# A change to a kernel

A Trainium2 kernel in Tile for eight cores. Each change is traced through the code before it is run; then its result is given, and at the end why.

## The inputs

From the reference program:

~~~python
D_MODEL = 2048
BATCH = 1
SEQ = 512
DEPTH = 1
DEC_BATCH = 1
DEC_SEQ = 1024
PAST_LEN = 128
HEAD_DIM = 64
N_HEADS_A = 16
N_KV_HEADS_A = 4
GROUP_A = N_HEADS_A // N_KV_HEADS_A
WINDOW = 128
BLOCK = 128
N_HEADS_B = 8
D_A = N_HEADS_A * HEAD_DIM
D_KV_A = N_KV_HEADS_A * HEAD_DIM
D_B = N_HEADS_B * 2 * HEAD_DIM
D_MIX = D_A + D_B
SPLIT_WIDTHS = [D_A, D_KV_A, D_KV_A, D_A, D_B, D_B, D_B, D_B]
D_IN_PROJ = sum(SPLIT_WIDTHS)
SPLIT_POINTS = [int(c) for c in np.cumsum(SPLIT_WIDTHS)[:-1]]
NUM_BUCKETS = 32
MAX_DISTANCE = 128
EPS = 1e-6
kernel_name = "hymba_swa_sink_diffattn_t5bias_encoder"
_drawn_inputs = setup_float32
def setup_float32(seed: int = 0) -> dict:
    key = jax.random.key(0)
    ks = jax.random.split(key, 13)
    f32 = jnp.float32
    return {
        "x_prompt": jax.random.normal(ks[0], (BATCH, SEQ, D_MODEL), f32),
        "x_sample": jax.random.normal(ks[1], (DEC_BATCH, DEC_SEQ, D_MODEL), f32),
        "norm_g": 1.0 + 0.05 * jax.random.normal(ks[2], (DEPTH, D_MODEL), f32),
        "w_in": jax.random.normal(ks[3], (DEPTH, D_MODEL, D_IN_PROJ), f32) * D_MODEL ** -0.5,
        "w_out": jax.random.normal(ks[4], (DEPTH, D_MIX, D_MODEL), f32) * D_MIX ** -0.5,
        "sink": 0.5 * jax.random.normal(ks[5], (DEPTH, N_HEADS_A), f32),
        "lambda_q1": 0.1 * jax.random.normal(ks[6], (DEPTH, HEAD_DIM), f32),
        "lambda_k1": 0.1 * jax.random.normal(ks[7], (DEPTH, HEAD_DIM), f32),
        "lambda_q2": 0.1 * jax.random.normal(ks[8], (DEPTH, HEAD_DIM), f32),
        "lambda_k2": 0.1 * jax.random.normal(ks[9], (DEPTH, HEAD_DIM), f32),
        "subln_g": 1.0 + 0.05 * jax.random.normal(ks[10], (DEPTH, 2 * HEAD_DIM), f32),
        "rel_bias": 0.1 * jax.random.normal(ks[11], (NUM_BUCKETS, N_HEADS_A + N_HEADS_B), f32),
        "final_g": 1.0 + 0.05 * jax.random.normal(ks[12], (D_MODEL,), f32),
    }
def setup_float32(seed=0):
    import zlib
    import numpy as np
    out = dict(_drawn_inputs(seed))
    spreads = {}
    factors = {'sink': 8.0, 'lambda_q1': 6.483, 'lambda_k2': 8.0, 'subln_g': 3.083}
    for name, (base, spread) in spreads.items():
        noise = np.random.default_rng([zlib.crc32(name.encode()), seed]).standard_normal(out[name].shape)
        drawn = base * np.exp(spread * noise) if base else spread * noise
        out[name] = __import__('jax').numpy.asarray(drawn.astype(out[name].dtype))
    for name, factor in factors.items():
        out[name] = (out[name] * factor).astype(out[name].dtype)
    return out
def setup_inputs():
    return {k: jnp.asarray(v).astype(jnp.bfloat16) for k, v in setup_float32(0).items()}
~~~

## The kernel

This version passes the check below.

~~~python
import numpy as np
import ml_dtypes
from concourse import bass, mybir
from concourse.libnrt import PhysicalAddress, get_dma_mask_from_physical, logical_to_physical_core_id
BF = mybir.dt.bfloat16
F32 = mybir.dt.float32
ACTF = mybir.ActivationFunctionType
OP = mybir.AluOpType
AX = mybir.AxisListType
GROUPS = [list(range(8))]
D = 2048
EPS = 1e-6
KB_ = 1024
L_MIN, L_MAX = 1e-20, 1e20
B_MIN, B_MAX = 2e-9, 5e8
def input_shard_spec():
    return {}
def _bucket(rel):
    n = abs(rel)
    if n < 8:
        b = n
    else:
        b = 15
        for lo, hi, v in ((8, 12, 8), (12, 16, 9), (16, 23, 10), (23, 32, 11), (32, 46, 12), (46, 64, 13), (64, 91, 14)):
            if lo <= n < hi:
                b = v
    return b + (16 if rel > 0 else 0)
def _consts():
    oh = np.zeros((32, 512), np.float32)
    mask = np.ones((3, 512), np.float32)
    for i in range(511):
        rel = 255 - i
        oh[_bucket(rel), i] = 1.0
        if abs(rel) > 128:
            mask[0:2, i] = 0.0
    ident = np.eye(128, dtype=np.float32)
    anti = ident[::-1].copy()
    pair = (np.arange(128)[:, None] % 32 == np.arange(128)[None, :] % 32).astype(np.float32) / D
    bf = ml_dtypes.bfloat16
    ohr = np.zeros_like(oh)
    ohr[:, :511] = oh[:, 510::-1]
    amask = np.zeros((3, 512), np.float32)
    amask[mask == 0] = -1e30
    amask[:, :511] = amask[:, 510::-1]
    return oh.astype(bf), mask, ident.astype(bf), anti.astype(bf), pair, ohr.astype(bf), amask
def kernel(tc, ins, outs):
    nc = tc.nc
    oh_np, mask_np, ident_np, anti_np, pair_np, ohr_np, amask_np = _consts()
    c_oh = nc.inline_tensor(oh_np, name="c_oh")
    c_mask = nc.inline_tensor(mask_np, name="c_mask")
    c_id = nc.inline_tensor(ident_np, name="c_id")
    c_anti = nc.inline_tensor(anti_np, name="c_anti")
    c_pair = nc.inline_tensor(pair_np, name="c_pair")
    w_in = ins["w_in"][0]
    w_out = ins["w_out"][0]
    xs = ins["x_sample"][0]
    xp = ins["x_prompt"][0]
    c_ohr = nc.inline_tensor(ohr_np, name="c_ohr")
    c_amask = nc.inline_tensor(amask_np, name="c_amask")
    u_dram = nc.dram_tensor("u_scratch", [3, 512], BF)
    u2_dram = nc.dram_tensor("u2_scratch", [3, 512], BF)
    pidS = nc.sync.partition_id()
    pidV = nc.vector.partition_id()
    pidA = nc.scalar.partition_id()
    with (
        tc.sbuf_pool(name="map", bufs=1) as mp,
        tc.sbuf_pool(name="keep", bufs=1) as kp,
        tc.sbuf_pool(name="work", bufs=2) as wk,
        tc.psum_pool(name="psum", bufs=1) as ps,
    ):
        def mtile(shape, dt, name, off):
            return mp.tile(shape, dt, name=name, offset=off)
        xT = [mtile([128, 8, 8, 128], BF, f"xT{b}", b * 16 * KB_) for b in range(3)]
        Wt = mtile([128, 16, 384], BF, "Wt", 48 * KB_)
        Wg = mtile([128, 16, 448], BF, "Wg", 60 * KB_)
        xown = [mtile([128, 2, 1024], BF, f"xown{b}", (112 + 4 * b) * KB_) for b in range(3)]
        mine = [mtile([128, 8, 128], BF, f"mine{b}", (108, 110, 116)[b] * KB_) for b in range(3)]
        kvg = [mtile([128, 8, 4, 64], BF, "kvg0", 100 * KB_), mtile([128, 8, 4, 64], BF, "kvg1", 104 * KB_),
               kp.tile([128, 8, 4, 64], BF, name="kvg2")]
        WO_OFF = [0, 4, 8, 12, 116, 120, 124, 16, 20, 24, 28, 48, 52, 56, 32, 36]
        man = tc.manual_schedule(engines={mybir.EngineType.PE, mybir.EngineType.Pool, mybir.EngineType.DVE, mybir.EngineType.Activation, mybir.EngineType.SP})
        man.__enter__()
        xsrc = [xs[0:512], xs[512:1024], xp]
        par = pidS % 2
        x2_first = []
        def load_x(b):
            rows = bass.ds((pidS // 2) * 128, 128)
            x2_first[:] = [nc.sync.dma_start(out=xown[b][:, 0, :], in_=xsrc[b][rows, bass.ds(par * 1024, 1024)])]
            nc.sync.dma_start(out=xown[b][:, 1, :], in_=xsrc[b][rows, bass.ds((1 - par) * 1024, 1024)])
        load_x(0)
        ident = kp.tile([128, 128], BF, name="ident")
        nc.scalar.dma_start(out=ident[:], in_=c_id[:, :])
        grow = kp.tile([8, 128], BF, name="grow")
        nc.sync.dma_start(out=grow[:], in_=ins["norm_g"][0].rearrange("(k p) -> k p", p=128)[bass.ds(par * 8, 8), :])
        w_k = w_in.rearrange("(k p) c -> p k c", p=128)
        def load_w(k0, k1, q=nc.sync):
            sl = slice(k0, k1)
            o = []
            pid = pidS if q is nc.sync else pidA
            own = lambda c0: bass.ds(pid * 128 + c0, 128)
            kv = bass.ds((pid // 2) * 64 + (pid % 2) * 256 + 1024, 64)
            for dst, src in ((Wt[:, sl, 0:128], own(2560)), (Wt[:, sl, 128:256], own(3584)), (Wt[:, sl, 256:384], own(0)),
                             (Wg[:, sl, 0:128], own(1536)), (Wg[:, sl, 128:256], own(4608)), (Wg[:, sl, 256:384], own(5632)),
                             (Wg[:, sl, 384:448], kv)):
                o.append(q.dma_start(out=dst, in_=w_k[:, sl, src]))
            return o
        load_w(0, 4)
        oh = mtile([32, 512], BF, "oh", 76 * KB_)
        nc.sync.dma_start(out=oh[:], in_=c_oh[:, :])
        mask = mtile([3, 512], F32, "mask", 77 * KB_)
        nc.sync.dma_start(out=mask[:], in_=c_mask[:, :])
        anti = kp.tile([128, 128], BF, name="anti")
        nc.sync.dma_start(out=anti[:], in_=c_anti[:, :])
        rb = kp.tile([32, 3], BF, name="rb")
        nc.sync.dma_start(out=rb[:, 0:2], in_=ins["rel_bias"][:, bass.ds(pidS * 2, 2)])
        nc.sync.dma_start(out=rb[:, 2:3], in_=ins["rel_bias"][:, bass.ds(pidS + 16, 1)])
        w_after = load_w(8, 12)
        load_w(4, 6)
        load_x(1)
        load_w(6, 8)
        load_w(12, 14)
        bcon = kp.tile([128, 4], BF, name="bcon")
        lam4 = kp.tile([128, 4, 64], BF, name="lam4")
        subr = kp.tile([128, 128], BF, name="subr")
        pair = kp.tile([128, 128], F32, name="pair")
        def small_consts():
            first = nc.sync.dma_start(out=bcon[:, 0:1], in_=ins["rel_bias"][15:16, bass.ds(pidS + 16, 1)].partition_broadcast(128))
            nc.sync.dma_start(out=bcon[:, 1:2], in_=ins["rel_bias"][31:32, bass.ds(pidS + 16, 1)].partition_broadcast(128))
            nc.sync.dma_start(out=bcon[:, 2:4], in_=ins["sink"][0:1, bass.ds(pidS * 2, 2)].partition_broadcast(128))
            nc.sync.dma_start(out=subr[:], in_=ins["subln_g"][0:1, :].partition_broadcast(128))
            for i, n in enumerate(("lambda_q1", "lambda_k1", "lambda_q2", "lambda_k2")):
                nc.sync.dma_start(out=lam4[:, i, :], in_=ins[n][0:1, :].partition_broadcast(128))
            nc.sync.dma_start(out=pair[:], in_=c_pair[:, :])
            return first
        wz = mtile([128, 512], BF, "wz", 120 * KB_)
        nc.vector.memset(wz[:], 0.0)
        warm = kp.tile([128, 8], F32, name="warm")
        nc.vector.memset(warm[:, bass.ds((pidV // 2) * 2, 1)], 0.0)
        neghalf = kp.tile([128, 1], F32, name="neghalf")
        nc.vector.memset(neghalf[:], -0.5)
        obs = [kp.tile([128, 129], F32, name=f"ob{i}") for i in range(3)]
        for i in range(3):
            nc.vector.memset(obs[i][:, 128:129], (128 * EPS) ** 0.5)
        gT = kp.tile([128, 8], F32, name="gT")
        pg = ps.tile([128, 8], BF, name="pg", tag="tp")
        nc.tensor.transpose(pg[:], grow[:], ident[0:8, 0:8])
        nc.vector.tensor_copy(gT[:], pg[:])
        def warm_up(n, nm):
            dz = ps.tile([128, 512], F32, name=f"dz{nm}", tag="pv")
            for _ in range(n):
                nc.tensor.matmul(dz[:], lhsT=wz[:, 0:128], rhs=wz[:], start=True, stop=True)
        warm_up(7, 0)
        mas = [kp.tile([128, 8, 2, 32], BF, name=f"ma{u}") for u in range(6)]
        cm1 = tc.collective(replica_groups=GROUPS, shared_outs=[t[:] for t in xT] + [t[:] for t in mas[:3]] + [t[:] for t in kvg], sems=14)
        cc1 = cm1.__enter__()
        def hold(inst, until, why):
            tc.add_manual_dep(inst, until.name, mybir.DependencyInfo(mybir.DependencyClass.Sync, mybir.DependencyReason.DATA), reason=why)
        def prep_stats(b):
            x2 = xown[b]
            junk = mtile([128, 1024], BF, f"junkA{b}", 124 * KB_)
            junk2 = mtile([128, 1024], BF, f"junkB{b}", 126 * KB_)
            ss = wk.tile([128, 2], F32, name=f"ss{b}", tag="ssx")
            nc.scalar.activation(junk[:], x2[:, 1, :], ACTF.Square, scale=D ** -0.5, accum_out=ss[:, 0:1])
            nc.vector.tensor_tensor_reduce(out=junk2[:], in0=x2[:, 0, :], in1=x2[:, 0, :], scale=1.0 / D, scalar=0.0,
                                           op0=OP.mult, op1=OP.add, accum_out=ss[:, 1:2])
            ms = wk.tile([128, 1], F32, name=f"ms{b}", tag="msx")
            nc.vector.tensor_scalar(ms[:], ss[:, 0:1], ss[:, 1:2], EPS, OP.add, OP.add)
            rr = wk.tile([128, 1], F32, name=f"rr{b}", tag="rrx")
            nc.gpsimd.tensor_tensor(rr[:], ms[:], neghalf[:], OP.pow)
            nc.vector.tensor_scalar(x2[:, 0, :], x2[:, 0, :], rr[:], None, OP.mult)
        def prep_tr(b, qs=(0, 1)):
            x2 = xown[b]
            for q in qs:
                pt = ps.tile([128, 4, 128], BF, name=f"pt{b}{q}", tag="st" if b == 0 else "tp", bufs=2 if b == 0 else 1)
                for k in range(4):
                    kk = 4 * q + k
                    nc.tensor.transpose(pt[:, k, :], x2[:, 0, kk * 128:kk * 128 + 128], ident[:])
                cuts = (0, 1, 2, 4) if b == 0 and q == 0 else (0, 4)
                for k0, k1 in zip(cuts, cuts[1:]):
                    kk, st_ = 4 * q + k0, k1 - k0
                    ev = nc.vector.tensor_tensor(mine[b][:, kk:kk + st_, :], pt[:, k0:k0 + st_, :],
                                                 gT[:, kk:kk + st_].unsqueeze(2).broadcast_to([128, st_, 128]), OP.mult)
                if b == 0 and q == 1:
                    hold(w_after[0].ins, ev.ins, "weights behind the first gather")
                if b == 2:
                    gather(b, ((4 * q, 4 * q + 4, 2 * b + 1 + q),))
        def gather(b, pieces, after=None):
            incs = []
            for lo, hi, q in pieces:
                incs.append(cc1.remote_dma_broadcast_einops(xT[b][:, :, lo:hi, :], mine[b][:, lo:hi, :], remote_sem=cc1.sems[q],
                                                            repeat="R p k f -> S p R k f"))
                if after is not None:
                    hold(cc1.triggers[-1].ins, after.ins, "second half behind the weights")
            for (lo, hi, q), inc in zip(pieces, incs):
                cc1.wait_inc(cc1.sems[q], inc, acquire=[xT[b][:, :, lo:hi, :]])
        prep_stats(0)
        prep_tr(0)
        gather(0, ((0, 1, 13), (1, 2, 0), (2, 4, 1)))
        warm_up(5, 1)
        E = kp.tile([128, 3, 384], BF, name="E")
        Hk = kp.tile([128, 3, 384], BF, name="Hk")
        ok3 = kp.tile([3, 1], F32, name="ok3")
        okp = kp.tile([128, 1], F32, name="okp")
        allok = kp.tile([128, 8, 1], F32, name="allok")
        flag = kp.tile([1, 1], mybir.dt.int32, name="flag")
        lall = kp.tile([128, 12, 4], F32, name="lall")
        ones = kp.tile([128, 1], F32, name="ones")
        def in_range(out, v, lo, hi, nm, a=None):
            p, f = v.shape[0], v.free_size()
            if a is None:
                a = wk.tile([p, f], F32, name=f"ra{nm}", tag=f"ra{nm}", bufs=1)
            nc.vector.tensor_scalar(a[:], v, lo, None, OP.is_ge)
            nc.vector.scalar_tensor_tensor(a[:], v, hi, a[:], OP.is_le, OP.mult)
            nc.vector.tensor_reduce(out, a[:], AX.X, OP.min)
        def u_table():
            pu = ps.tile([3, 512], F32, name="pu", tag="tp")
            nc.tensor.matmul(pu[:], lhsT=rb[:], rhs=oh[:], start=True, stop=True)
            uf = mtile([3, 512], F32, "uf", 79 * KB_)
            nc.scalar.activation(uf[:], pu[:], ACTF.Exp)
            in_range(ok3[:], uf[:], B_MIN, B_MAX, "u", mtile([3, 512], F32, "rau", 82 * KB_))
            ub = mtile([3, 512], BF, "ub", 81 * KB_)
            nc.vector.tensor_tensor(ub[:], uf[:], mask[:], OP.mult)
            nc.gpsimd.dma_start(out=u_dram[:, :], in_=ub[:])
        def hk_load():
            for h in range(3):
                base = u_dram[h:h + 1, 0:384]
                src = bass.AP(tensor=base.tensor, offset=base.offset, ap=[[1, 128], [1, 384]])
                nc.gpsimd.dma_start(out=Hk[:, h, :], in_=src)
        def e_table(h):
            if True:
                pe = ps.tile([128, 384], F32, name=f"pe{h}", tag="tp")
                nc.tensor.matmul(pe[:], lhsT=anti[:], rhs=Hk[:, h, :], start=True, stop=True)
                nc.vector.tensor_copy(E[:, h, :], pe[:])
        SEQ = [(0, 1024), (1024, 512)]
        qA = kp.tile([128, 1536], BF, name="qA")
        qB = kp.tile([128, 1536], BF, name="qB")
        kB = kp.tile([128, 1536], BF, name="kB")
        kA = kp.tile([128, 1536], BF, name="kA")
        vv = kp.tile([128, 12, 194], BF, name="vv")
        g2 = kp.tile([128, 12, 256], BF, name="g2")
        nc.gpsimd.memset(vv[:, :, 64:65], 1.0)
        nc.gpsimd.memset(vv[:, :, 193:194], 1.0)
        SLOT = {"qB": 0, "kB": 128, "qA": 256}
        QK = {"qA": qA, "qB": qB, "kB": kB}
        KORD = [0, 1, 2, 3, 8, 9, 10, 11, 4, 5, 6, 7, 12, 13, 14, 15]
        def mm_T(acc, b, nm, k):
            nc.tensor.matmul(acc, lhsT=Wt[:, k, SLOT[nm]:SLOT[nm] + 128], rhs=xT[b][:, k // 8:8:2, k % 8, :], start=(k == KORD[0]), stop=(k == KORD[-1]))
        def mm_tok(acc, b, i, k, c0=0, c1=448):
            nc.tensor.matmul(acc, lhsT=xT[b][:, 2 * i + k // 8, k % 8, :], rhs=Wg[:, k, c0:c1], start=(k == KORD[0]), stop=(k == KORD[-1]))
        def ev_T(acc, b, nm):
            nc.scalar.copy(QK[nm][:, b * 512:b * 512 + 512], acc)
        def ev_gate(t):
            nc.gpsimd.tensor_tensor(g2[:, t, 128:256], g2[:, t, 128:256], sub4[:], OP.mult)
        def ev_tok(acc, b, i, gate=True):
            t = b * 4 + i
            th = wk.tile([128, 2, 128], F32, name=f"th{t}", tag="th", bufs=2)
            gsrc = bass.AP(tensor=acc.tensor, offset=acc.offset, ap=[acc.ap[0], [256, 2], [1, 128]])
            nc.scalar.activation(th[:], gsrc, ACTF.Tanh, scale=0.5)
            nc.vector.scalar_tensor_tensor(g2[:, t, :].rearrange("p (s c) -> p s c", s=2), th[:], 1.0, gsrc, OP.add, OP.mult)
            if gate:
                ev_gate(t)
            nc.vector.tensor_copy(vv[:, t, 65:193], acc[:, 128:256])
        def kv_send(b, srcs):
            kvm = wk.tile([128, 4, 64], BF, name=f"kvm{b}", tag="kvm", bufs=2)
            for dst, src in srcs:
                nc.vector.tensor_copy(kvm[:, dst, :], src)
            inc = cc1.remote_dma_broadcast_einops(kvg[b][:], kvm[:], remote_sem=cc1.sems[10 + b], repeat="R p t d -> S p R t d")
            cc1.wait_inc(cc1.sems[10 + b], inc, acquire=[kvg[b][:]])
        KD = {}
        def kv_recv(b):
            sl = (pidV // 2) * 2
            kd = wk.tile([128, 4, 2, 64], BF, name=f"kd{b}", tag="kd", bufs=1)
            nc.vector.tensor_copy(kd[:], kvg[b][:, bass.ds(sl, 1), :, :].rearrange("p r t d -> p (r t) d").unsqueeze(2).broadcast_to([128, 4, 2, 64]))
            nc.vector.tensor_copy(vv[:, 4 * b:4 * b + 4, 0:64], kvg[b][:, bass.ds(sl + 1, 1), :, :].rearrange("p r t d -> p (r t) d"))
            KD[b] = kd
        def tr_k(b):
            kd = KD[b]
            pk = ps.tile([128, 4, 128], BF, name=f"pk{b}", tag="tp")
            for i in range(4):
                nc.tensor.transpose(pk[:, i, :], kd[:, i, :, :].rearrange("p a d -> p (a d)"), ident[:])
            nc.vector.tensor_copy(kA[:, b * 512:b * 512 + 512], pk[:].rearrange("p t c -> p (t c)"))
        PB = {}
        PBOFF = [76, 80, 84, 88, 92, 96, 100, 112]
        def b_scores(s, kb, q0):
            t0, n = SEQ[s]
            nb = n // 128
            if q0 == 0:
                if s == 1:
                    PB[s, kb] = mtile([128, 2, 512], BF, f"PBp{kb}", (104 + 2 * kb) * KB_)
                else:
                    PB[s, kb] = mtile([128, 2, 1024], BF, f"PBs{kb}", PBOFF[kb] * KB_)
            pb = PB[s, kb]
            if True:
                st = ps.tile([128, 2, 512], F32, name=f"stB{s}{kb}{q0}", tag="st", bufs=2)
                for c in range(2):
                    nc.tensor.matmul(st[:, c, :], lhsT=kB[64 * c:64 * c + 64, t0 + kb * 128:t0 + kb * 128 + 128],
                                     rhs=qB[64 * c:64 * c + 64, t0 + q0:t0 + q0 + 512], start=True, stop=True)
                a, z = q0 // 128, q0 // 128 + 4
                segs = [(a, min(z, kb - 1), bconf[:, 1:2]), (max(a, kb - 1), min(z, kb + 2), None), (max(a, kb + 2), z, bconf[:, 0:1])]
                for lo, hi, bias in segs:
                    if lo >= hi:
                        continue
                    o = pb[:, :, lo * 128:hi * 128]
                    i_ = st[:, :, lo * 128 - q0:hi * 128 - q0]
                    if bias is None:
                        nc.scalar.activation(o, i_, ACTF.Exp, scale=0.125)
                        j0 = (lo - kb + 1) * 128
                        w = (hi - lo) * 128
                        nc.vector.tensor_tensor(o, o, E[:, 2:3, j0:j0 + w].broadcast_to([128, 2, w]), OP.mult)
                    else:
                        nc.scalar.activation(o, i_, ACTF.Exp, scale=0.125, bias=bias)
        PA = {}
        def a_scores(s, kb):
            t0, n = SEQ[s]
            nb = n // 128
            lo, hi = max(0, kb - 1), min(nb, kb + 2)
            w = (hi - lo) * 128
            j0 = (lo - kb + 1) * 128
            st = ps.tile([128, 2, 512], F32, name=f"stA{s}{kb}", tag="st", bufs=2)
            for h in range(2):
                nc.tensor.matmul(st[:, h, 0:w], lhsT=kA[64 * h:64 * h + 64, t0 + kb * 128:t0 + kb * 128 + 128],
                                 rhs=qA[64 * h:64 * h + 64, t0 + lo * 128:t0 + hi * 128], start=True, stop=True)
            pa = wk.tile([128, 2, 384], BF, name=f"PA{s}{kb}", tag="PA", bufs=8)
            PA[s, kb] = (pa, lo)
            nc.scalar.activation(pa[:, :, 0:w], st[:, :, 0:w], ACTF.Exp, scale=0.125)
            nc.vector.tensor_tensor(pa[:, :, 0:w], pa[:, :, 0:w], E[:, 0:2, j0:j0 + w], OP.mult)
        def new_mT(u):
            return wk.tile([128, 8, 2, 32], BF, name=f"mT{u}", tag="mT", bufs=3)
        MX = {}
        def pv_block(s, qb, tag="pv"):
            t0, n = SEQ[s]
            nb = n // 128
            t = t0 // 128 + qb
            nbuf = 1 if tag == "pv" else 2
            if tag == "st":
                pv = ps.tile([128, 2, 512], F32, name=f"pv{t}", tag=tag, bufs=2)[:, 0, :]
            else:
                pv = ps.tile([128, 512], F32, name=f"pv{t}", tag=tag, bufs=nbuf)
            kbs = list(range(max(0, qb - 1), min(nb, qb + 2)))
            for h in range(2):
                for kb in kbs:
                    pa, lo = PA[s, kb]
                    j = (qb - lo) * 128
                    nc.tensor.matmul(pv[:, 129 * h:129 * h + 65], lhsT=pa[:, h, j:j + 128], rhs=vv[:, t0 // 128 + kb, 0:65],
                                     start=(kb == kbs[0]), stop=(kb == kbs[-1]))
            for c in range(2):
                for kb in range(nb):
                    nc.tensor.matmul(pv[:, 194 + 129 * c:323 + 129 * c], lhsT=PB[s, kb][:, c, qb * 128:qb * 128 + 128],
                                     rhs=vv[:, t0 // 128 + kb, 65:194], start=(kb == 0), stop=(kb == nb - 1))
            nc.vector.tensor_tensor(lall[:, t, :], pv[:, 64:452:129], es4[:], OP.add)
            pv_tail(t, pv)
        def pv_tail(t, pv):
            rc = wk.tile([128, 4], F32, name=f"rc{t}", tag="rc", bufs=4)
            nc.vector.reciprocal(rc[:], lall[:, t, :])
            nc.vector.tensor_tensor(rc[:], rc[:], mul4[:], OP.mult)
            t1 = wk.tile([128, 128], F32, name=f"t1{t}", tag="t1")
            nc.scalar.activation(t1[:], pv[:, 194:322], ACTF.Copy, scale=rc[:, 2:3])
            ob = obs[t % 3]
            nc.vector.scalar_tensor_tensor(ob[:, 0:128], pv[:, 323:451], rc[:, 3:4], t1[:], OP.mult, OP.add)
            mx = wk.tile([128, 256], BF, name=f"mx{t}", tag="mx")
            for h in range(2):
                nc.vector.scalar_tensor_tensor(mx[:, 64 * h:64 * h + 64], pv[:, 129 * h:129 * h + 64], rc[:, h:h + 1],
                                               g2[:, t, 64 * h:64 * h + 64], OP.mult, OP.mult)
            oj = wk.tile([128, 129], BF, name=f"oj{t}", tag="oj")
            sB = wk.tile([128, 1], F32, name=f"sB{t}", tag="sB", bufs=4)
            nc.scalar.activation(oj[:], ob[:], ACTF.Square, scale=128 ** -0.5, accum_out=sB[:])
            rB = wk.tile([128, 1], F32, name=f"rB{t}", tag="rB", bufs=4)
            nc.gpsimd.tensor_tensor(rB[:], sB[:], neghalf[:], OP.pow)
            MX[t] = (mx, ob, rB)
        def mix_b(t):
            mx, ob, rB = MX[t]
            nc.vector.scalar_tensor_tensor(mx[:, 128:256], ob[:, 0:128], rB[:], g2[:, t, 128:256], OP.mult, OP.mult)
        def tr_m(t, mT, mixed=False):
            if not mixed:
                mix_b(t)
            mx = MX[t][0]
            pm = ps.tile([128, 2, 128], BF, name=f"pm{t}", tag="tp")
            for a in range(2):
                nc.tensor.transpose(pm[:, a, :], mx[:, 128 * a:128 * a + 128], ident[:])
            qi = t % 2
            nc.vector.tensor_copy(mT[:, 4 * qi:4 * qi + 4, :, :].rearrange("p s a t -> p a s t"),
                                  pm[:].rearrange("p a (s t) -> p a s t", s=4))
        def a2a(u, mT):
            cc, sem = (cc1, 7 + u) if u < 3 and not CC2 else (CC2[-1], 6 + u)
            inc = cc.remote_dma_broadcast_einops(mas[u][:], mT[:], remote_sem=cc.sems[sem], rearrange="R p S a t -> S p R a t")
            cc.wait_inc(cc.sems[sem], inc, acquire=[mas[u][:]])
        CC2 = []
        accs = []
        accs.append(ps.tile([128, 512], F32, name="ip0", tag="mm", bufs=2))
        accs.append(ps.tile([128, 512], F32, name="ip1", tag="mm", bufs=2))
        s0 = ps.tile([128, 2, 512], F32, name="ip2", tag="st", bufs=2)
        s1 = ps.tile([128, 2, 512], F32, name="ip3", tag="st", bufs=2)
        a6 = ps.tile([128, 512], F32, name="ip6", tag="pv")
        views = [accs[0][:], accs[1][:], s0[:, 0, :], s0[:, 1, :], s1[:, 0, :], s1[:, 1, :], a6[:]]
        for j, k in enumerate(KORD):
            for i, nm in enumerate(("qB", "kB", "qA")):
                mm_T(views[i], 0, nm, k)
            for i in range(4):
                mm_tok(views[3 + i][:, 0:448], 0, i, k)
            if j == 0:
                u_table()
                gather(0, ((4, 8, 2),), w_after[4])
            if j == 7:
                prep_stats(1)
                w_last = load_w(14, 16, nc.scalar)
            if j == 9:
                prep_tr(1, (0,))
            if j == 10:
                prep_tr(1, (1,))
                gather(1, ((0, 4, 3), (4, 8, 4)), w_last[3])
                hold(small_consts().ins, cc1.triggers[-1].ins, "small loads behind the second gather")
                load_x(2)
                hk_load()
        fgb = kp.tile([128, 512], BF, name="fgb")
        xres = kp.tile([128, 6, 512], BF, name="xres")
        def out_consts():
            for j in range(4):
                hs = slice(32 * j, 32 * j + 32)
                cs = slice(512 * j, 512 * j + 512)
                nc.sync.dma_start(out=fgb[hs, :], in_=ins["final_g"][cs].unsqueeze(0).partition_broadcast(32))
                nc.sync.dma_start(out=xres[hs, 0:4, :], in_=xs.rearrange("(u t) c -> t u c", u=4)[bass.ds(pidS * 32, 32), :, cs])
                nc.sync.dma_start(out=xres[hs, 4:6, :], in_=xp.rearrange("(u t) c -> t u c", u=2)[bass.ds(pidS * 32, 32), :, cs])
        for i, nm in enumerate(("qB", "kB", "qA")):
            ev_T(views[i], 0, nm)
        kv_send(0, [(i, views[3 + i][:, 384:448]) for i in range(4)])
        for i in range(4):
            ev_tok(views[3 + i], 0, i, False)
        sub4 = kp.tile([128, 128], BF, name="sub4")
        bconf = kp.tile([128, 2], F32, name="bconf")
        es4 = kp.tile([128, 4], F32, name="es4")
        lj = kp.tile([128, 64], F32, name="lj")
        ls = kp.tile([128, 2], F32, name="ls")
        mul4 = kp.tile([128, 4], F32, name="mul4")
        out_consts()
        def consts_a():
            nc.vector.tensor_copy(bconf[:], bcon[:, 0:2])
            nc.vector.tensor_scalar(sub4[:], subr[:], 0.4, None, OP.mult)
        def consts_b():
            nc.vector.memset(es4[:], 0.0)
            nc.scalar.activation(es4[:, 0:2], bcon[:, 2:4], ACTF.Exp)
            for i in range(2):
                nc.vector.tensor_tensor_reduce(out=lj[:], in0=lam4[:, 2 * i, :], in1=lam4[:, 2 * i + 1, :], scale=1.0, scalar=0.0,
                                               op0=OP.mult, op1=OP.add, accum_out=ls[:, i:i + 1])
            nc.scalar.activation(ls[:], ls[:], ACTF.Exp)
            nc.vector.memset(mul4[:, 0:2], 0.5)
            nc.vector.memset(mul4[:, 2:3], 1.0)
            nc.vector.tensor_tensor(mul4[:, 3:4], ls[:, 1:2], ls[:, 0:1], OP.subtract)
            nc.vector.tensor_scalar(mul4[:, 3:4], mul4[:, 3:4], -0.2, None, OP.add)
        w_ok = w_out.rearrange("(k p) c -> p k c", p=128)
        WO = {}
        def load_wo(lo, hi):
            t = mtile([128, hi - lo, 2048], BF, f"wo{lo}", WO_OFF[lo] * KB_)
            nc.sync.dma_start(out=t[:], in_=w_ok[:, lo:hi, :])
            for kc in range(lo, hi):
                WO[kc] = t[:, kc - lo, :]
        KVB = {}
        def groups(b):
            out = []
            def eighth(box, mk, one, fin, q):
                def go():
                    if q == 0:
                        box.append(mk())
                    for k in KORD[2 * q:2 * q + 2]:
                        one(box[0][:], k)
                    if q == 7:
                        fin(box[0][:])
                return go
            for nm in ("kB", "qB", "qA"):
                box = []
                mk = lambda nm=nm: ps.tile([128, 512], F32, name=f"ac{nm}{b}", tag="mm", bufs=2)
                for q in range(8):
                    out.append((0.53, 0.48 * (q == 7), eighth(box, mk, lambda a, k, nm=nm: mm_T(a, b, nm, k), lambda a, nm=nm: ev_T(a, b, nm), q)))
                if nm == "kB":
                    for i in range(4):
                        def kv_quarter(i=i, box=KVB.setdefault(b, [])):
                            if i == 0:
                                box.append(ps.tile([128, 4, 64], F32, name=f"akv{b}", tag="mm", bufs=2))
                            for k in KORD:
                                mm_tok(box[0][:, i, :], b, i, k, 384, 448)
                            if i == 3:
                                kv_send(b, [(slice(0, 4), box[0][:])])
                        out.append((0.53, 0.0, kv_quarter))
            for i in range(4):
                box = []
                mk = lambda i=i: ps.tile([128, 512], F32, name=f"at{b}{i}", tag="mm", bufs=2)
                for q in range(8):
                    out.append((0.4, 0.27 * (q == 7), eighth(box, mk, lambda a, k, i=i: mm_tok(a[:, 0:384], b, i, k, 0, 384), lambda a, i=i: ev_tok(a, b, i), q)))
            return out
        def run(groups_, fills):
            for i, g in enumerate(groups_):
                g()
                for f in fills.get(i, ()):
                    f()
        def plan(groups_, units, events, t_act):
            t, free, todo = 0.0, [t_act, t_act], list(units)
            done = {}
            def more(limit, need=2):
                nonlocal t, t_act
                while todo:
                    ready = [u for u in todo if u[0] in done and done[u[0]] + u[1] <= t][:2]
                    if len(ready) < min(need, len(todo)) or max(free) > limit:
                        return
                    t = max(t, max(free)) + 0.22
                    for b, u in enumerate(ready):
                        todo.remove(u)
                        u[4]()
                        t += u[2]
                        t_act = max(t_act, t + 0.25) + u[3]
                        free[b] = t_act + 0.25
            done[None] = 0.0
            for i, (pe, act, g) in enumerate(groups_):
                g()
                t += pe
                if act:
                    t_act = max(t_act, t + 0.25) + act
                done[i] = t + 1.0
                for name, f in events.get(i, ()):
                    f()
                    done[name] = t + 1.0
                more(t)
            while todo:
                t = max([t] + free + [min(done[u[0]] + u[1] for u in todo)])
                more(t, 1)
        B = lambda s, kb, q0=0: (lambda: b_scores(s, kb, q0))
        A = lambda s, kb: (lambda: a_scores(s, kb))
        TK = lambda b: (lambda: tr_k(b))
        KR = lambda b: (lambda: kv_recv(b))
        def half(gs):
            cuts = [(0, 4), (4, 8), (8, 10), (10, 12)] + [(i, i + 4) for i in range(12, len(gs), 4)]
            return [lambda lo=lo, hi=hi: [g[2]() for g in gs[lo:hi]] for lo, hi in cuts]
        ucost = lambda s, kb, q0: 0.95 + 0.2 * ((q0 // 128 < kb - 1) + (q0 // 128 + 4 > kb + 2))
        bu = lambda kb, q0, dep: (dep, 0.0, 0.27, ucost(0, kb, q0), B(0, kb, q0))
        au = lambda kb, dep: (dep, 0.0, 0.2, 0.8, A(0, kb))
        units = [bu(kb, 0, "E2") for kb in range(4)] + [bu(4, 0, 7), bu(5, 0, 7)] + [au(kb, "k0") for kb in range(3)]
        units += [bu(0, 512, 19), bu(1, 512, 19), bu(6, 0, 7), bu(2, 512, 19), bu(3, 512, 19), bu(7, 0, 7), au(3, "k1")]
        units += [bu(4, 512, 19), au(4, "k1"), bu(5, 512, 19), au(5, "k1"), bu(6, 512, 19), au(6, "k1"), bu(7, 512, 19), au(7, "k1")]
        W_ = lambda lo, hi: ("w", lambda: load_wo(lo, hi))
        ET = lambda h: (f"E{h}", lambda: e_table(h))
        plan(groups(1), units, {
            3: [ET(0)],
            5: [ET(1)],
            7: [ET(2), ("c", consts_a)],
            12: [("g", lambda: [ev_gate(i) for i in range(4)])],
            20: [("c", consts_b)],
            13: [("r", KR(0))],
            17: [("k0", TK(0))],
            18: [("p", lambda: prep_stats(2))],
            25: [("r", KR(1)), ("p", lambda: prep_tr(2, (0,)))],
            28: [("p", lambda: prep_tr(2, (1,)))],
            31: [("k1", TK(1))],
            34: [W_(0, 2)],
            42: [W_(2, 4)],
            50: [W_(4, 7)],
        }, 4.0)
        man.__exit__(None, None, None)
        mTs = [new_mT(u) for u in range(6)]
        PV = lambda s, qb, tag="pv": (lambda: pv_block(s, qb, tag))
        TM = lambda t, mT: (lambda: tr_m(t, mT))
        def SEND(b, mT):
            return lambda: a2a(b, mT)
        run(half(groups(2)), {
            0: [PV(0, 0), lambda: load_wo(7, 9)],
            1: [lambda: load_wo(9, 11)],
            2: [TM(0, mTs[0]), PV(0, 1)],
            4: [TM(1, mTs[0]), SEND(0, mTs[0]), PV(0, 2)],
            5: [PV(0, 3), lambda: load_wo(11, 14)],
            6: [TM(2, mTs[1]), B(1, 0)],
            7: [PV(0, 4), TM(3, mTs[1]), SEND(1, mTs[1])],
            8: [B(1, 1)],
            9: [TM(4, mTs[2]), PV(0, 5), KR(2)],
            10: [B(1, 2), TK(2)],
            11: [TM(5, mTs[2]), SEND(2, mTs[2]), PV(0, 6)],
            12: [B(1, 3), A(1, 0)],
            13: [PV(0, 7), A(1, 1)],
            14: [TM(6, mTs[3]), A(1, 2)],
            15: [A(1, 3)],
        })
        load_wo(14, 15)
        load_wo(15, 16)
        YOFF = [40, 60, 68, 76, 84, 92]
        YA = [mtile([128, 8, 512], BF, f"yall{u}", YOFF[u] * KB_) for u in range(6)]
        PY = {}
        FAST = 4
        def op_part(u, lo, hi):
            if lo == 0:
                PY[u] = ps.tile([128, 512], F32, name=f"py{u}", tag="mm", bufs=2)
            py, ma = PY[u], mas[u]
            if lo == 0 and u >= FAST:
                for j in range(4):
                    nc.tensor.matmul(py[32 * j:32 * j + 32, :], lhsT=ident[:, 32 * j:32 * j + 32], rhs=xres[:, u, :],
                                     start=True, stop=False, tile_position=(0, 32 * j))
            for kc in range(lo, hi):
                a, r = kc // 8, kc % 8
                for j in range(4):
                    nc.tensor.matmul(py[32 * j:32 * j + 32, :], lhsT=ma[:, r, a, :], rhs=WO[kc][:, j * 512:j * 512 + 512],
                                     start=(kc == 0 and u < FAST), stop=(kc == 15), tile_position=(0, 32 * j))
        FIN = {}
        def op_fin(u):
            py = PY[u]
            z = wk.tile([128, 512], F32, name=f"z{u}", tag="z")
            zj = wk.tile([128, 512], BF, name=f"zj{u}", tag="zj")
            zs = wk.tile([128, 1], F32, name=f"zs{u}", tag="zs")
            if u < FAST:
                nc.vector.tensor_tensor(z[:], py[:], xres[:, u, :], OP.add)
            nc.scalar.activation(zj[:], z[:] if u < FAST else py[:], ACTF.Square, accum_out=zs[:])
            FIN[u] = (z, zs)
        ZR = {}
        def op_out(u):
            z, zs = FIN[u]
            pz = ps.tile([128, 1], F32, name=f"pz{u}", tag="tp")
            nc.tensor.matmul(pz[:], lhsT=pair[:], rhs=zs[:], start=True, stop=True)
            zr = wk.tile([128, 1], F32, name=f"zr{u}", tag="zr")
            zm = wk.tile([128, 1], F32, name=f"zm{u}", tag="zm")
            nc.vector.tensor_scalar(zm[:], pz[:], EPS, None, OP.add)
            if u >= FAST:
                nc.vector.tensor_tensor(z[:], PY[u][:], fgb[:], OP.mult)
            nc.gpsimd.tensor_tensor(zr[:], zm[:], neghalf[:], OP.pow)
            ZR[u] = zr
        def op_send(u):
            z, zr = FIN[u][0], ZR[u]
            y = wk.tile([128, 512], BF, name=f"y{u}", tag="y")
            if u < FAST:
                nc.vector.scalar_tensor_tensor(y[:], z[:], zr[:], fgb[:], OP.mult, OP.mult)
            else:
                nc.vector.tensor_scalar(y[:, 0:352], z[:, 0:352], zr[:], None, OP.mult)
                nc.scalar.activation(y[:, 352:512], z[:, 352:512], ACTF.Copy, scale=zr[:])
            yall = YA[u]
            cc = CC2[-1]
            o = outs[1][0][u * 256:u * 256 + 256] if u < 4 else outs[0][0][(u - 4) * 256:(u - 4) * 256 + 256]
            if True:
                for arm in tc.SwitchCoreId([mybir.EngineType.Pool, mybir.EngineType.SP], n=256):
                    rank = arm.logical % 8
                    node = arm.node_id_4 & 1
                    first = arm.logical % 128 - rank
                    phys = [logical_to_physical_core_id(first + r, node, trn_type="TRN2") for r in range(8)]
                    to = PhysicalAddress.from_phys(phys[0])
                    cc.remote_dma(yall[:, rank, :], y[:], remote_sem=cc.sems[u], pid=to.pnc, routing_id=to.rid,
                                  dma_engine_mask=get_dma_mask_from_physical(phys[rank], phys[0]))
                    if rank == 0:
                        total = sum(bin(get_dma_mask_from_physical(p, phys[0])).count("1") for p in phys)
                        cc.wait_inc(cc.sems[u], total, acquire=[yall[:]])
                        for j in range(4):
                            nc.sync.dma_start(out=o.rearrange("(r t) c -> t r c", t=32)[:, :, j * 512:j * 512 + 512], in_=yall[32 * j:32 * j + 32, :, :])
        cm1.__exit__(None, None, None)
        cm2 = tc.collective(replica_groups=GROUPS, shared_outs=[t[:] for t in YA] + [t[:] for t in mas[3:]] + [allok[:]], sems=13)
        CC2.append(cm2.__enter__())
        man = tc.manual_schedule(engines={mybir.EngineType.PE, mybir.EngineType.Pool, mybir.EngineType.DVE, mybir.EngineType.Activation, mybir.EngineType.SP})
        man.__enter__()
        OP_ = lambda u, lo: (lambda: op_part(u, lo, lo + 2))
        FI = lambda u: (lambda: op_fin(u))
        OU = lambda u: (lambda: op_out(u))
        OS = lambda u: (lambda: op_send(u))
        def check_local():
            nc.vector.memset(ones[:], 1.0)
            in_range(okp[:], lall[:].rearrange("p t m -> p (t m)"), L_MIN, L_MAX, "l")
            nc.vector.tensor_tensor(okp[0:3, :], okp[0:3, :], ok3[:], OP.mult)
            inc = CC2[0].remote_dma_broadcast_einops(allok[:], okp[:], remote_sem=CC2[0].sems[12], repeat="R p f -> S p R f")
            CC2[0].wait_inc(CC2[0].sems[12], inc, acquire=[allok[:]])
        def check_all():
            oks = wk.tile([128, 1], F32, name="oks", tag="oks", bufs=1)
            nc.vector.tensor_reduce(oks[:], allok[:].rearrange("p r f -> p (r f)"), AX.X, OP.add)
            pf = ps.tile([1, 1], F32, name="pf", tag="tp")
            nc.tensor.matmul(pf[:], lhsT=oks[:], rhs=ones[:], start=True, stop=True)
            nc.vector.tensor_scalar(flag[:], pf[:], 1023.5, None, OP.is_lt)
        MB = lambda t: (lambda: mix_b(t))
        TP = lambda t, mT: (lambda: tr_m(t, mT, True))
        run([OP_(u, lo) for u in range(6) for lo in range(0, 16, 2)], {
            0: [TM(7, mTs[3]), SEND(3, mTs[3])],
            1: [PV(1, 0)],
            5: [MB(8), PV(1, 1, "st")],
            7: [TP(8, mTs[4])],
            8: [FI(0)],
            9: [MB(9), PV(1, 2)],
            11: [TP(9, mTs[4]), SEND(4, mTs[4])],
            12: [OU(0)],
            13: [MB(10), PV(1, 3, "st")],
            14: [OS(0)],
            15: [TP(10, mTs[5])],
            16: [FI(1)],
            18: [MB(11)],
            19: [TP(11, mTs[5]), SEND(5, mTs[5])],
            20: [OU(1)],
            22: [OS(1)],
            23: [check_local],
            24: [FI(2)],
            28: [OU(2)],
            30: [OS(2)],
            32: [FI(3)],
            34: [check_all],
            36: [OU(3)],
            38: [OS(3)],
            40: [FI(4)],
            42: [OU(4)],
            44: [OS(4)],
            47: [FI(5), OU(5), OS(5)],
        })
        man.__exit__(None, None, None)
        cm2.__exit__(None, None, None)
        unsafe = nc.values_load(flag[0:1, 0:1], min_val=0, max_val=1)
        with tc.If(unsafe != 0):
            ohr = mtile([32, 512], BF, "ohr", 100 * KB_)
            nc.sync.dma_start(out=ohr[:], in_=c_ohr[:, :])
            amask = mtile([3, 512], F32, "amask", 101 * KB_)
            nc.sync.dma_start(out=amask[:], in_=c_amask[:, :])
            pu = ps.tile([3, 512], F32, name="pu2", tag="tp")
            nc.tensor.matmul(pu[:], lhsT=rb[:], rhs=ohr[:], start=True, stop=True)
            ub = mtile([3, 512], BF, "ub2", 103 * KB_)
            nc.vector.tensor_tensor(ub[:], pu[:], amask[:], OP.add)
            nc.sync.dma_start(out=u2_dram[:, :], in_=ub[:])
            Hk2 = mtile([128, 3, 384], BF, "Hk2", 104 * KB_)
            Fb = mtile([128, 3, 384], F32, "Fb", 108 * KB_)
            for h in range(3):
                base = u2_dram[h:h + 1, 0:384]
                nc.sync.dma_start(out=Hk2[:, h, :], in_=bass.AP(tensor=base.tensor, offset=base.offset, ap=[[1, 128], [1, 384]]))
            for h in range(3):
                pe = ps.tile([128, 384], F32, name=f"pf{h}", tag="tp")
                nc.tensor.matmul(pe[:], lhsT=anti[:], rhs=Hk2[:, h, :], start=True, stop=True)
                nc.vector.tensor_copy(Fb[:, h, :], pe[:])
            sinkf = mtile([128, 2], F32, "sinkf", 113 * KB_)
            nc.vector.tensor_copy(sinkf[:], bcon[:, 2:4])
            sc = mtile([128, 1024], F32, "sc", 100 * KB_)
            pp = mtile([128, 1024], BF, "pp", 104 * KB_)
            ppT = mtile([128, 8, 128], BF, "ppT", 106 * KB_)
            def safe_block(s, qb):
                t0, n = SEQ[s]
                nb, t = n // 128, t0 // 128 + qb
                qs = slice(t0 + qb * 128, t0 + qb * 128 + 128)
                pv = ps.tile([128, 512], F32, name=f"spv{t}", tag="pv")
                for m in range(4):
                    is_a, i = m < 2, m % 2
                    rows = slice(64 * i, 64 * i + 64)
                    st = ps.tile([128, 2, 512], F32, name=f"sst{t}{m}", tag="st", bufs=2)
                    stf = st[:].rearrange("p a f -> p (a f)")
                    a, z = max(0, qb - 1), min(nb, qb + 2)
                    lo, hi = (a, z) if is_a else (0, nb)
                    q_, k_ = (qA, kA) if is_a else (qB, kB)
                    for f0 in range(lo * 128, hi * 128, 512):
                        f1 = min(f0 + 512, hi * 128)
                        nc.tensor.matmul(stf[:, f0 - lo * 128:f1 - lo * 128], lhsT=q_[rows, qs], rhs=k_[rows, t0 + f0:t0 + f1], start=True, stop=True)
                    w = (hi - lo) * 128
                    cs = lambda x, y: slice((x - lo) * 128, (y - lo) * 128)
                    nc.vector.scalar_tensor_tensor(sc[:, cs(a, z)], stf[:, cs(a, z)], 0.125,
                                                   Fb[:, i if is_a else 2, (a - qb + 1) * 128:(z - qb + 1) * 128], OP.mult, OP.add)
                    for x, y, col in ((lo, a, 0), (z, hi, 1)):
                        if x < y:
                            nc.vector.tensor_scalar(sc[:, cs(x, y)], stf[:, cs(x, y)], 0.125, bconf[:, col:col + 1], OP.mult, OP.add)
                    mx_ = wk.tile([128, 2], F32, name=f"smx{t}{m}", tag="smx")
                    nc.vector.tensor_reduce(mx_[:, 0:1], sc[:, 0:w], AX.X, OP.max)
                    if is_a:
                        nc.vector.tensor_tensor(mx_[:, 0:1], mx_[:, 0:1], sinkf[:, i:i + 1], OP.max)
                    nc.vector.tensor_scalar(mx_[:, 0:1], mx_[:, 0:1], -1.0, None, OP.mult)
                    nc.scalar.activation(pp[:, 0:w], sc[:, 0:w], ACTF.Exp, bias=mx_[:, 0:1], accum_out=lall[:, t, m:m + 1])
                    if is_a:
                        nc.scalar.activation(mx_[:, 1:2], sinkf[:, i:i + 1], ACTF.Exp, bias=mx_[:, 0:1])
                        nc.vector.tensor_tensor(lall[:, t, m:m + 1], lall[:, t, m:m + 1], mx_[:, 1:2], OP.add)
                    for kb in range(lo, hi):
                        pt = ps.tile([128, 128], BF, name=f"spt{t}{m}{kb}", tag="tp")
                        nc.tensor.transpose(pt[:], pp[:, cs(kb, kb + 1)], ident[:])
                        nc.vector.tensor_copy(ppT[:, kb - lo, :], pt[:])
                    vs = slice(0, 65) if is_a else slice(65, 194)
                    off = 129 * i + (0 if is_a else 194)
                    for kb in range(lo, hi):
                        nc.tensor.matmul(pv[:, off:off + vs.stop - vs.start], lhsT=ppT[:, kb - lo, :], rhs=vv[:, t0 // 128 + kb, vs],
                                         start=(kb == lo), stop=(kb == hi - 1))
                pv_tail(t, pv)
            cm3 = tc.collective(replica_groups=GROUPS, shared_outs=[x[:] for x in YA] + [x[:] for x in mas], sems=12)
            CC2.append(cm3.__enter__())
            for u in range(6):
                mT = new_mT(10 + u)
                for qi in range(2):
                    t = 2 * u + qi
                    safe_block(0 if t < 8 else 1, t % 8)
                    tr_m(t, mT)
                a2a(u, mT)
            for u in range(6):
                op_part(u, 0, 16)
                op_fin(u)
                op_out(u)
                op_send(u)
            cm3.__exit__(None, None, None)
~~~

## The check

Each version is built for the chip and then run in the instruction-level simulator with its race detector on. The run must end, and the outputs must be finite and agree with the reference within bounds. A version can fail by a data race, a semaphore race, a deadlock, NaN or inf, wrong values, a read of memory that it has not written, or a refusal by the build. The simulator fills memory that was never written with NaN and refuses most reads of bytes that still belong to an earlier tile. Tile gives a tile its slot at its first write; tiles of one tag take their slots in the order in which the code first writes them, while other ready work may be reordered; a deadlock over slots is found when the kernel is built.

## Change 1, to the kernel above

~~~diff
--- before.py
+++ after.py
@@ -249,6 +249,8 @@
             nc.tensor.matmul(acc, lhsT=xT[b][:, 2 * i + k // 8, k % 8, :], rhs=Wg[:, k, c0:c1], start=(k == KORD[0]), stop=(k == KORD[-1]))
         def ev_T(acc, b, nm):
             nc.scalar.copy(QK[nm][:, b * 512:b * 512 + 512], acc)
+        def ev_v(acc, t):
+            nc.vector.tensor_copy(vv[:, t, 65:193], acc[:, 128:256])
         def ev_gate(t):
             nc.gpsimd.tensor_tensor(g2[:, t, 128:256], g2[:, t, 128:256], sub4[:], OP.mult)
         def ev_tok(acc, b, i, gate=True):
@@ -259,7 +261,7 @@
             nc.vector.scalar_tensor_tensor(g2[:, t, :].rearrange("p (s c) -> p s c", s=2), th[:], 1.0, gsrc, OP.add, OP.mult)
             if gate:
                 ev_gate(t)
-            nc.vector.tensor_copy(vv[:, t, 65:193], acc[:, 128:256])
+                ev_v(acc, t)
         def kv_send(b, srcs):
             kvm = wk.tile([128, 4, 64], BF, name=f"kvm{b}", tag="kvm", bufs=2)
             for dst, src in srcs:
@@ -424,6 +426,8 @@
             ev_T(views[i], 0, nm)
         kv_send(0, [(i, views[3 + i][:, 384:448]) for i in range(4)])
         for i in range(4):
+            ev_v(views[3 + i], i)
+        for i in range(4):
             ev_tok(views[3 + i], 0, i, False)
         sub4 = kp.tile([128, 128], BF, name="sub4")
         bconf = kp.tile([128, 2], F32, name="bconf")
@@ -537,9 +541,9 @@
         W_ = lambda lo, hi: ("w", lambda: load_wo(lo, hi))
         ET = lambda h: (f"E{h}", lambda: e_table(h))
         plan(groups(1), units, {
-            3: [ET(0)],
-            5: [ET(1)],
-            7: [ET(2), ("c", consts_a)],
+            5: [ET(0)],
+            7: [ET(1), ("c", consts_a)],
+            10: [ET(2)],
             12: [("g", lambda: [ev_gate(i) for i in range(4)])],
             20: [("c", consts_b)],
             13: [("r", KR(0))],
~~~

### Trace

1. Hunks in order.
- Hunk 1 adds `ev_v(acc, t)`: VectorE copies PSUM `acc[:, 128:256]` to `vv[:, t, 65:193]`.
- Hunk 2 removes that copy from the end of `ev_tok` and puts `ev_v(acc, t)` under `if gate:`.
- Hunk 3 adds four `ev_v(views[3 + i], i)` ahead of the four `ev_tok(..., False)` calls for batch 0.
- Hunk 4 moves `ET(0)` from event 3 to 5, `ET(1)` from 5 to 7 and `ET(2)` from 7 to 10. These use tag "tp", `Hk` and `E[:, h, :]`. `consts_a` stays at 7.

2. Hunks 1 to 3: is every slice of `vv` still written once?
- Batch 0 passes `gate=False`, so `ev_tok` skips the copy, and the new loop writes t = 0..3.
- `groups(1)` and `groups(2)` call `ev_tok(a, b, i)` with `gate=True`, so t = 4..7 and 8..11 are written inside it.
- All 12 indices are covered, and column 193 keeps its memset of 1.0.

3. Are operands and order sound for the moved copies?
- The views are 512 fp32 columns wide. `views[3]` is `s0[:, 0, :]`, `views[4]` is `s0[:, 1, :]`, `views[5]` is `s1[:, 0, :]` and `views[6]` is `a6`, so 128:256 is in range for each.
- The copy reads one PSUM input on VectorE and writes bf16 to SBUF. The Trainium skill's PSUM page lets VectorE read PSUM.
- The values come after `k = KORD[-1]`, which carries `stop`.
- The `ev_tok` calls still read the same accumulators afterwards, before any later tile of tags "st" or "pv" is first written. Tile adds the cross-engine waits, including VectorE against ScalarE in one bank. This closes.

4. Hunk 4: are the inputs of the later `e_table` calls still there? `Hk` is filled by `hk_load()` at j == 10 of the first projection and `anti` is in `kp`; neither is rewritten. The "tp" order becomes pe0, pe1, pe2, then `pk0` at 17, each evacuated by its own `tensor_copy`. This closes.

5. Who reads `E[:, 2]`, and can `plan` issue a reader before event 10?
- The units `bu(0..3, 0, "E2")` are gated by the event name.
- `bu(4, 0, 7)` and `bu(5, 0, 7)` are gated only by group 7.
- For `b_scores(0, 4, 0)`: kb = 4, a = 0, z = 4. The segments are (0, min(4, 3) = 3, bias), (max(0, 3) = 3, min(4, 6) = 4, None) and (6, 4), which is empty.
- The middle segment is not empty. It has lo = 3, hi = 4, j0 = (3-4+1)*128 = 0 and w = 128, so `nc.vector.tensor_tensor(o, o, E[:, 2:3, j0:j0 + w]...)` reads `E[:, 2, 0:128]`.
- For kb = 5 the middle segment is (4, 4), which is empty.

6. `plan` by hand. Groups 0..7 are kB eighths and 8..11 are kv quarters, each 0.53.
- i = 0: t = 0.53; no named dependency is done.
- i = 7: t = 4.24, `done[7] = 5.24`. The events run `ET(1)` and `consts_a`. `act` 0.48 gives t_act = max(4.0, 4.49) + 0.48 = 4.97; `free` stays [4.0, 4.0]. Nothing is ready, as 5.24 > 4.24.
- i = 8: t = 4.77, still below 5.24.
- i = 9: t = 5.30, and 5.24 <= 5.30. "E2" is not in `done`, so the first two ready units are `bu(4, 0, 7)` and `bu(5, 0, 7)`. The count 2 meets `need`, and `max(free)` = 4.0 does not exceed 5.30. `u[4]()` is called for both.
- i = 10 is the first time `ET(2)` is called.
- In the old order `ET(2)` ran at i = 7, and at i = 9 the first two ready were kb = 0 and 1.

7. Could anything else have filled `E[:, 2]`, or could the order be repaired at run time?
- The only writer of `E` is `nc.vector.tensor_copy(E[:, h, :], pe[:])`; calls 0 and 1 at i = 5 and 7 fill h = 0 and 1 only. `E` is its own tile in `kp` with `bufs=1`.
- The section lies under `manual_schedule` naming DVE, so code order is kept: the multiply precedes the copy on the strict FIFO VectorE queue. The later write becomes a write after read and cannot supply the value.

8. Consequence: the multiply takes 128 x 128 unwritten bf16 values, filled with NaN, into `PB[0, 4]` columns 384:512. `pv_block(0, 3)` would carry them on. `bconf`, read by the bias segments, is safe, as `consts_a` runs at i = 7. At i >= 10 the remaining readers follow `ET(2)`; A units wait for "k0" at 17 and find h = 0, 1 written.

9. Weighing: the `vv` move is complete. The fault is the kb = 4 unit, issued at i = 9 on a plan fixed at build time, so it is met on every schedule. The first thing met is a read of never-written SBUF; NaN in the scores is its effect. The forecast is a failure by that read, with a NaN report as the alternative naming.

Verdict before the run: it reads memory that it has not written, or goes out of bounds (chance of passing: 3 in 100).

### Result

The version read memory that it had not written, or went out of bounds.

~~~text
concourse.bass_interp.WorkerFailure: Worker process crashed during simulation: 2 (exit code 1), 3 (exit code 1), 8 (exit code 1)
Worker 2 raised RuntimeError: Attempt to read data for sbuf tensor E_253 (id: 48) accessed memory that's uninitialized
(The other workers' errors are in this exception's `raised`, and on stderr.)
~~~

## Trying a fix

Steps 5 to 8 found this: the message's never-written read of `E_253` is the kb = 4 unit reading `E[:, 2]` at i = 9, before `10: [ET(2)]`. The table must precede that unit; gating it on "E2" would pull kb = 6 over `kvg0` before `KR(0)`.

~~~diff
--- before.py
+++ after.py
@@ -544,5 +544,5 @@
             5: [ET(0)],
             7: [ET(1), ("c", consts_a)],
-            10: [ET(2)],
+            9: [ET(2)],
             12: [("g", lambda: [ev_gate(i) for i in range(4)])],
             20: [("c", consts_b)],
~~~

Events of i = 9 run before `more(t)`, so the copy into `E[:, 2]` precedes the kb = 4 multiply on VectorE. "E2" becomes done at 6.30, still above 5.30, so kb = 4 and 5 are chosen as before. The next pair is taken at i = 14, after `KR(0)`, which keeps kb = 6 off `kvg0`. All three tables stay later than originally. The remaining risk is a fault in this new unit order that the first failure hid. Chance of passing: 90 in 100.

The patched version passed the check.

The run confirms that with `9: [ET(2)]` the version passes; the patched version was not run on a chip. The patch cures the fault, since the write now precedes the kb = 4 multiply. It gives up one group of the delay of `ET(2)`. One way to keep event 10 would be to gate kb = 4 on "E2" and kb = 6 on "r", which is untested. No run tested the `vv` hunks alone.

## Why change 1 failed

The rule comes from the code: every unit that multiplies by `E[:, 2]` must be emitted after `ET(2)`. A unit's own gate need not name that table, so the planned order has to supply it. Before the change `ET(2)` ran at i = 7, ahead of any unit.

A chip would be harmed (not run): in the manual DVE section the multiply precedes the copy into `E`, so leftover bytes scale part of `PB[0, 4]`.

The trace in hindsight. The forecast was right. Step 6 decided it, with step 5's segment arithmetic; both recount.

Step 3 is false in its mapping: "`views[3]` is `s0[:, 0, :]`, `views[4]` is `s0[:, 1, :]`, `views[5]` is `s1[:, 0, :]`". In the list, `s0[:, 0, :]` is `views[2]`; `views[3]` is `s0[:, 1, :]`, `views[4]` is `s1[:, 0, :]` and `views[5]` is `s1[:, 1, :]`. Each is still 512 columns wide, so the range finding stands. Step 8's "A units wait for "k0" at 17" holds only for kb = 0 to 2; the A units of kb = 3 to 7 wait for "k1" at 31. Both events come after `ET(0)` and `ET(1)`, so its finding stands.

The result settles step 9's alternative naming: the checker stopped at the read itself, not at a later NaN. The trace named no second fault. The patched version keeps the moved `vv` copies and passes.

To carry over. When a table's producer is moved later in a planned schedule, recompute when each consumer becomes ready, including those gated on some other event, and check by their index ranges whether they read that table.
